# A change to a kernel

A Trainium2 kernel in raw Bass. Each change is traced through the code before it is run; then its result is given, and at the end why.

## The inputs

From the reference program:

~~~python
D_MODEL = 1024
BATCH = 1
SEQ = 256
DEPTH = 4
N_MIXERS = 3
HEAD_DIM = 64
RMS_EPS = 1e-6
NSA_HEADS = 16
NSA_GROUPS = 4
NSA_REP = NSA_HEADS // NSA_GROUPS
NSA_KV = NSA_GROUPS * HEAD_DIM
CMP_BLOCK = 32
CMP_STRIDE = 16
CMP_HIDDEN = 256
SLC_BLOCK = 64
SLC_TOPK = 16
WINDOW = 512
WIN_QBLOCK = 128
NSA_Q_CHUNK = 64
NSA_IN = NSA_HEADS * HEAD_DIM + 6 * NSA_KV + 3 * NSA_HEADS
NSA_SPLITS = [NSA_HEADS * HEAD_DIM + i * NSA_KV for i in range(7)]
MOBA_HEADS = 16
MOBA_BLOCK = 256
MOBA_TOPK = 3
MOBA_Q_CHUNK = 32
CONV_WIDTH = 3
D_FF = -(-8 * D_MODEL // (3 * 256)) * 256
DEPTH_2 = 2
GRID_W = 64
CTX_LEN = 256
Q_BLOCK = 128
ROPE_THETA = 10000.0
LN_EPS = 1e-5
D_FF_2 = 4 * D_MODEL
MLA_HEADS = 8
MLA_Q_RANK = 512
MLA_KV_RANK = 256
MLA_NOPE = 128
MLA_ROPE = 64
MLA_V = 128
NA_HEADS = 16
NA_HEAD_DIM = D_MODEL // NA_HEADS
NA_WIN_ROWS = 8
NA_WIN_COLS = 16
GQA_HEAD_DIM = 128
GQA_Q_HEADS = D_MODEL // GQA_HEAD_DIM
GQA_KV_HEADS = GQA_Q_HEADS // 4
def setup_inputs(seed=0):
    out = dict(first_inputs(seed))
    for name, value in second_inputs(seed + 1).items():
        if name != "x":
            out[name + "_2"] = value
    return out
def setup_inputs(seed=0):
    import zlib
    import numpy as np
    out = dict(_drawn_inputs(seed))
    spreads = {}
    factors = {'norm_final': 3.011,
     'nsa_cmp_pos_k': 6.396,
     'mla_q_norm_2': 8.0,
     'mla_kv_norm_2': 8.0,
     'na_b_qkv_2': 8.0,
     'na_rpb_2': 8.0}
    for name, (base, spread) in spreads.items():
        noise = np.random.default_rng([zlib.crc32(name.encode()), seed]).standard_normal(out[name].shape)
        drawn = base * np.exp(spread * noise) if base else spread * noise
        out[name] = __import__('jax').numpy.asarray(drawn.astype(out[name].dtype))
    for name, factor in factors.items():
        out[name] = (out[name] * factor).astype(out[name].dtype)
    return out
~~~

## The kernel

This version passes the check below. Parts that the changes do not touch are left out, as marked.

~~~python
from contextlib import ExitStack
import concourse.bass as bass
from concourse import mybir
from concourse.alu_op_type import AluOpType as ALU
import numpy as np
ACT = mybir.ActivationFunctionType
F32 = mybir.dt.float32
F32R = mybir.dt.float32r
AX_X = mybir.AxisListType.X
P = 128
D = 1024
S = 256
KD = D // P
HD = 64
GROUPS, REP, HEADS = 4, 4, 16
KV = GROUPS * HD
CMP_BLOCK, CMP_STRIDE, CMP_HIDDEN = 32, 16, 256
# ... lines 18 to 34 left out
CTX = slice(0, S)
ALL = slice(0, 2 * S)
TILES = 16
UC = TILES * P
HALF_FT = FT // 2
SMALL_UNIT = 2 * P + 2 * HD + KD * 3 * HEADS
PROGRAM = [("nsa", 0), ("ffn", 0), ("moba", 0), ("ffn", 1), ("conv", 0), ("ffn", 2), ("nsa", 1), ("ffn", 3),
           ("enter", 0), ("mla", 0), ("mlp", 0), ("na", 0), ("mlp", 1)]
WIDTHS = {
    "nsa": [UC] * 13 + [SMALL_UNIT] + [UC] * 5,
# ... lines 45 to 52 left out
UNIT_WIDTHS = [w for stage, _ in PROGRAM for w in WIDTHS[stage]]
U = len(UNIT_WIDTHS)
SLOTS = 3
# ... lines 56 to 61 left out
def _stream():
    units = [(stage, arg, j) for stage, arg in PROGRAM for j in range(len(WIDTHS[stage]))]
    stream, ada = [("weights", n) for n in range(SLOTS)], 0
    for u in range(U):
        if u + SLOTS < U:
            stream.append(("weights", u + SLOTS))
        if u + 1 < U:
            stage, arg, j = units[u + 1]
            many = int(j in ADA_AT.get(stage, ()))
            if stage == "mlp":
                many = ADA_MLP[arg][j]
            for _ in range(many):
                stream.append(("ada", ada))
# ... lines 75 to 80 stand in the diff
_at = 0
for _name, _width in [
    ("norm_mix", 4 * KD), ("rms_eps", 1), ("ident", P), ("ones", P), ("norm_ffn", 4 * KD), ("norm_final", KD), ("ada_b", MOD_TILES),
    ("ln1_g", 2 * KD), ("ln1_b", 2 * KD), ("ln2_g", 2 * KD), ("ln2_b", 2 * KD), ("q_norm", QR), ("kv_norm", KR),
    ("na_bq", KD), ("na_bk", KD), ("conv_w", 3 * KD), ("pos", 2 * 2 * CMP_BLOCK // 2), ("ln_eps", 1),
# ... lines 86 to 104 left out
def halves(width):
    cut = -(-width // (2 * P)) * P
    return slice(0, cut), slice(cut, width)
def program(nc, weights, small, x_t, c_rows, ctx_t, na_bias, na_bv, out_t):
    with ExitStack() as ctx:
        def sem(name):
            return ctx.enter_context(nc.semaphore(name))
        def sb(name, shape, dt=F32):
            return ctx.enter_context(nc.sbuf_tensor(name, shape, dt))
        w_hi = sb("w_hi", [P, SLOTS, UC], F32R)
        w_lo_at = nc.sbuf_base
        w_lo = sb("w_lo", [P, SLOTS, UC], F32R)
# ... lines 117 to 141 left out
        sums = sb("sums", [P, 4, 4])
# ... lines 143 to 162 left out
        ps = ctx.enter_context(nc.psum_tensor("ps", [P, 8, 512], F32))
# ... lines 164 to 172 left out
        CMP_SUM = (5, 6)
        MEAN, TOK, SPREAD = 4, 5, 6
        STREAM_BANKS = [(4, 5, 5), (7, 6, 6)]
        def col(name, i=0, n=1):
            return sm[:, SMALL[name].start + i:SMALL[name].start + i + n]
# ... lines 178 to 186 stand in the diff
        ada_sum, c_late_ready = sem("ada_sum"), sem("c_late_ready")
        res_sq, res_acc, sum_done = sem("res_sq"), sem("res_acc"), sem("sum_done")
        std_ready = sem("std_ready")
        ln = {e: sem(f"ln_{e}") for e in ("pair", "shift", "squared", "added", "summed", "mean", "totals", "var", "std",
                                          "recip", "spread")}
        recip_ready, spread_done = sem("recip_ready"), sem("spread_done")
        centered, x_norm = sem("centered"), sem("x_norm")
        normed, norm_hi, operand = sem("normed"), sem("norm_hi"), sem("operand")
        hid_f, hid_h, hid_ready = sem("hid_f"), sem("hid_h"), sem("hid_ready")
        low_copied, gate_scaled, silu_done = sem("low_copied"), sem("gate_scaled"), sem("silu_done")
        dve_step, act_step = sem("dve_step"), sem("act_step")
# ... lines 198 to 205 stand in the diff
        low = {e: sem(f"low_{e}") for e in ("squared", "totals", "std", "recip", "spread")}
        low_high = {e: sem(f"low_high_{e}") for e in ("q", "k", "pe")}
        low_split = {e: sem(f"low_split_{e}") for e in ("q", "k", "pe")}
        na_high = {e: sem(f"na_high_{e}") for e in "qk"}
        na_split = {e: sem(f"na_split_{e}") for e in "qk"}
        bias_loaded = [sem(f"bias_loaded{i}") for i in range(4)]
        plain_high, plain_ready, rows_ready = sem("plain_high"), sem("plain_ready"), sem("rows_ready")
        plain_scaled, plain_relu = sem("plain_scaled"), sem("plain_relu")
        bv_loaded, stored, x_final, x_shared = sem("bv_loaded"), sem("stored"), sem("x_final"), sem("x_shared")
        def wait(eng, s, n):
            if n > 0:
                eng.wait_ge(s, n)
        def raw(u, c):
            return w_raw[:, u % SLOTS, c]
        def unit(cnt, rings, banks=None):
            u, made = cnt.next("unit"), []
            for j, ring in enumerate(rings):
                p = cnt.next(ring)
                last = j == len(rings) - 1
                made.append((banks[j] if banks else BANK[ring] + p % 2, p,
                             (unit_done, u + 1) if last else (mid_ready, cnt.next("mid") + 1)))
# ... lines 227 to 237 left out
        def tail(cnt):
            units, made = [cnt.next("unit") for _ in range(2)], []
            for c in (CTX, LAT):
                for i, ring in enumerate("DA"):
                    for m in range(2):
                        p = cnt.next(ring)
                        ends = c == LAT and m == 1
                        made.append(dict(c=c, u=units[i], m=m, k=4 + 2 * i + m, ring=ring, p=p, bank=BANK[ring] + p % 2,
                                         ready=(unit_done, units[i] + 1) if ends else (mid_ready, cnt.next("mid") + 1)))
# ... lines 247 to 249 left out
        def causal_pair(tile, q_tile, k_tile, v_of, first, last, gate_at=None, cmp=None):
# ... lines 251 to 341 left out
        NB = 2 * 16 * GROUPS * CS
        blk_n = blk_f.rearrange("p (n c) -> p n c", c=GROUPS * CS)
        blk = hid_hi[:, 0:2 * NB]
        blk_hi, blk_lo = (blk.rearrange("p (n x c) -> p n x c", x=2, c=GROUPS * CS)[:, :, x, :] for x in range(2))
# ... lines 346 to 354 left out
        gates_t = t_ring[0:3 * HEADS, 0, 0:S]
# ... lines 356 to 385 left out
        def _(sp):
            def load(at):
                kind, n = STREAM[at]
                width = STREAM_WIDTHS[at]
                src = weights[:, at * UC:at * UC + width]
                if kind == "ada":
                    wait(sp, ada_sum, 4 + 2 * (n - 1))
                    if n == ADA_EARLY:
                        sp.wait_ge(att["mla0"]["o_ready"], MLA_H)
                    if n == MOD_LAST:
# ... lines 396 to 403 stand in the diff
                tiles = slice(KD // 2 * h, KD // 2 * (h + 1))
                sp.dma_start(X[:, tiles, LAT], x_rows[:, tiles]).then_inc(x_loaded[h], 16)
            for at in range(1, len(STREAM)):
                load(at)
            out = out_t.rearrange("(k p) t -> p k t", p=P)
            for h in range(4):
                tiles = slice(2 * h, 2 * h + 2)
                sp.wait_ge(x_final, min(tiles.stop, END_SHARED))
                wait(sp, x_shared, tiles.stop - END_SHARED)
                sp.dma_start(out[:, tiles, :], X[:, tiles, LAT]).then_inc(stored, 16)
            sp.wait_ge(stored, 64)
        @block.tensor
        def _(pe):
            cnt = Counts()
            n = dict(tile=0, hid=0, ln=0, chain=0, squares=0, res=0, recip=0, unit=None, fresh=None)
            def mm(out, stationary, moving, start, stop):
                return nc.tensor.matmul(out, stationary, moving, start=start, stop=stop)
# ... lines 421 to 423 left out
            def weights_at(c):
                u = n["unit"]
                if u is not None and c.stop > halves(UNIT_WIDTHS[u])[0].stop:
                    wait(pe, lo_split, 2 * u + 2)
                    n["unit"] = None
            def wide_high(out, slot, tile, x, start, stop):
                c = slice(tile * P, tile * P + P)
                weights_at(c)
                return mm(out, w_hi[:, slot, c], x[2], start, stop)
            def wide_lows(out, slot, tile, xs):
                for k, x in enumerate(xs):
                    c = slice((tile + k) * P, (tile + k) * P + P)
                    weights_at(c)
                    last = mm(out[:, S:2 * S], w_lo[:, slot, c], x[0], False, False)
                return last
            def wide_highs(out, slot, tile, xs, start, stop):
                for k, x in enumerate(xs):
                    last = wide_high(out, slot, tile + k, x, start and k == 0, stop and k == len(xs) - 1)
                return last
            def wide_group(out, slot, tile, xs):
                wide_highs(out, slot, tile, xs[:-1], True, False)
                wide_lows(out, slot, tile, xs)
                return wide_high(out, slot, tile + len(xs) - 1, xs[-1], False, True)
            def fm_tile(out, slot, tile, x, start, stop):
                c = slice(tile * P, tile * P + P)
                weights_at(c)
                xh, xl = x
                mm(out, w_hi[:, slot, c], xh, start, False)
                mm(out, w_hi[:, slot, c], xl, False, False)
                return mm(out, w_lo[:, slot, c], xh, False, stop)
            def fm(out, slot, tile, xs, start=True, stop=True, tile_at=None):
                for k, x in enumerate(xs):
                    if tile_at:
                        tile_at(k)
                    last = fm_tile(out, slot, tile + k, x, start and k == 0, stop and k == len(xs) - 1)
                return last
            def tm(out, slot, cols, xs):
                for k, (xh, xl) in enumerate(xs):
                    c = cols(k)
                    weights_at(c)
                    mm(out, xh, w_hi[:, slot, c], k == 0, False)
                    mm(out, xl, w_hi[:, slot, c], False, False)
                    last = mm(out, xh, w_lo[:, slot, c], False, k == len(xs) - 1)
# ... lines 467 to 473 left out
            def fm_unit(rings, xs, tile_at=None, each=False, between=None):
                u, made = start_unit(rings)
                T = xs[0][0].shape[-1]
                tile_at = tile_at or operand_at
                if (each or n["fresh"] is not None) and len(rings) == 2:
                    for j in range(2):
                        start_product(rings[j], made[j][1])
                    for k, x in enumerate(xs):
                        tile_at(k)
                        for j, (bank, p, (ready, _)) in enumerate(made):
                            last = fm_tile(ps[:, bank, 0:T], u % SLOTS, j * len(xs) + k, x, k == 0, k == len(xs) - 1)
                            if k == len(xs) - 1:
                                last.then_inc(ready, 1)
                        if between:
                            between(k)
                    return
                for j, (bank, p, (ready, _)) in enumerate(made):
# ... lines 491 to 496 stand in the diff
                    last_unit["unit"], last_unit["made"] = start_unit("D" * tiles)
                for tt in tokens:
                    bank, p, (ready, _) = last_unit["made"][tt]
                    start_product("D", p)
                    tm(ps[:, bank, 0:KV], last_unit["unit"] % SLOTS, lambda k: slice(k * KV, (k + 1) * KV), raw_tokens(tt)).then_inc(ready, 1)
            def tm_unit(xs_of, halves, width, ncols):
                u, made = start_unit("D" * len(halves))
                for (bank, p, (ready, _)), (tt, c0) in zip(made, halves):
                    start_product("D", p)
                    tm(ps[:, bank, 0:ncols], u % SLOTS, lambda k: slice(k * width + c0, k * width + c0 + ncols),
# ... lines 507 to 511 left out
            def residual_sums():
                n["res"] += KD
                pe.wait_ge(res_acc, n["res"])
                for j in range(S // P):
                    last = mm(ps[:, STAT, j:j + 1], sq_sum[:, j * P:(j + 1) * P], ones[:, 0:1], True, True)
                last.then_inc(sum_done, 1)
            def residual_spread():
                n["recip"] += 1
                pe.wait_ge(recip_ready, n["recip"])
                for j in range(S // P):
                    last = mm(ps[:, STAT, j * P:(j + 1) * P], stat[:, j:j + 1].to_broadcast([P, P]), ident, True, True)
# ... lines 523 to 539 left out
            def pairs(rings, xs, units):
                for _ in range(units):
                    fm_unit(rings, xs)
            def out_units(src, tile_ready, between=None, begun=0, many=4, first="D"):
                for i in range(begun, many):
                    fm_unit(2 * ("D" if i else first), src, None if i else lambda k: pe.wait_ge(tile_ready, k + 1), i == 0,
                            between if i == 1 else None)
            def shift_mean(T):
                pe.wait_ge(ln["pair"], n["ln"] + 1)
                mm(ps[:, STAT, 0:T], ones, ln_sum[:, 0:T], True, True).then_inc(ln["shift"], 1)
            def layer_mean(c, bank):
                pe.wait_ge(ln["summed"], n["chain"])
                mm(ps[:, bank, 0:c.stop - c.start], ones, ln_sum[:, c], True, True).then_inc(ln["mean"], 1)
            def layer_totals(c, tok_bank, many):
# ... lines 554 to 556 left out
                for j in tokens:
                    at = c.start + j * P
                    mm(ps[:, tok_bank, j:j + 1], ln_sum[:, at:at + P], ones[:, 0:1], True, True)
                pe.wait_ge(ln["added"], n["squares"])
                for j in tokens:
                    at = c.start + j * P
                    last = mm(ps[:, tok_bank, 4 + j:5 + j], ln_sq[:, at:at + P], ones[:, 0:1], True, True)
                last.then_inc(ln["totals"], 1)
            def layer_spread(first, many, bank, at):
                pe.wait_ge(ln["recip"], n["chain"])
                for j in range(many):
                    last = mm(ps[:, bank, at + j * P:at + (j + 1) * P], ln_stat[:, 2, first + j:first + j + 1].to_broadcast([P, P]),
# ... lines 569 to 583 left out
            def layer_tail(src):
# ... lines 585 to 588 left out
                for q in made:
# ... lines 590 to 592 left out
                    xs = src(q["c"])
                    for k in range(KD):
                        last = fm_tile(ps[:, q["bank"], 0:S], q["u"] % SLOTS, q["m"] * KD + k, xs[k], k == 0, k == KD - 1)
# ... lines 596 to 602 left out
            def attention(name, src, last_values):
# ... lines 604 to 639 left out
                for i in range(N + 2):
                    if i == 1:
                        last_values()
                    if i < N:
                        wait(pe, a["s_taken"], 2 * i - 2)
                        both = items[2 * i:2 * i + 2]
                        for c in range(len(both[0]["scores"])):
# ... lines 647 to 650 left out
                            for t in range(3):
                                for e in range(2):
                                    cols, _, positions = both[e]["scores"][c]
                                    last = mm(ps[:, MLA_S[(2 * i + e) % 4], cols], *positions[t], False, t == 2)
# ... lines 655 to 667 left out
            def pair_scores(name, i, banks):
                heads = ITEMS[name][i]["heads"]
                for c in range(len(heads[0]["scores"])):
                    many = len(heads[0]["scores"][c][1])
                    for t in range(many):
                        for e in range(2):
                            cols, terms = heads[e]["scores"][c]
                            last = mm(ps[:, banks[e], cols], *terms[t], t == 0, t == many - 1)
# ... lines 676 to 693 left out
                        last = nc.tensor.matmul(ps[half(e), o, q], v, moving, start=it["first"] and j == 0,
                                                stop=j == many - 1, skip_group_check=True)
                last.then_inc(att[name]["pv_done"], 1)
            def pair_attention(name, src, beside, begun=0, behind=None):
# ... lines 698 to 700 left out
                def out_part(tiles):
# ... lines 702 to 706 left out
                    for k in tiles:
                        pe.wait_ge(a["o_ready"], k + 1)
                        for j, (bank, p, (ready, _)) in enumerate(out["made"]):
                            last = fm_tile(ps[:, bank, 0:S], out["unit"] % SLOTS, j * KD + k, src[k], k == 0, k == KD - 1)
# ... lines 711 to 739 left out
            def keep_warm(many):
                for _ in range(many):
                    mm(ps[:, WARM_BANK, :], still[:, 0:P], still, True, True)
            def run_nsa(j):
# ... lines 744 to 755 left out
                def values_unit():
                    u, made = start_unit("DD")
                    for tt, (bank, p, (ready, _)) in enumerate(made):
                        start_product("D", p)
                        tm(ps[:, bank, 0:KV], u % SLOTS, lambda k: slice(k * KV, (k + 1) * KV), raw_tokens(tt)).then_inc(ready, 1)
# ... lines 761 to 767 stand in the diff
                            last = mm(ps[:, GEL_BANK, (2 * kv + m) * N:(2 * kv + m + 1) * N], gel_raw[:, c:c + P], fold[:, :], True, True)
                    last.then_inc(nsa[j]["gelu_t"], 1)
# ... lines 770 to 776 stand in the diff
                        weights_at(c)
# ... lines 778 to 784 stand in the diff
                    last.then_inc(unit_done, 1)
                for kv in range(2):
                    for h in range(2):
                        compress(kv, h)
                        if (kv, h) != (1, 1):
# ... lines 790 to 794 left out
                def gates(ks):
                    for k in ks:
# ... lines 797 to 800 left out
                        mm(out, w_hi[:, u % SLOTS, c], xh, k == 0, False)
                        mm(out, w_hi[:, u % SLOTS, c], xl, False, False)
                        last = mm(out, w_lo[:, u % SLOTS, c], xh, False, k == KD - 1)
# ... lines 804 to 808 left out
                                    vg_lo[:, (m * GROUPS + g) * P:(m * GROUPS + g + 1) * P]) for m in range(2)])
                    return last
                def compressed_scores(b):
                    for t in range(2 * REP):
                        c = (b * 2 * REP + t) * 2 * CS
# ... lines 814 to 825 stand in the diff
                compressed_values((2, 3)).then_inc(v_ready, 1)
                pe.wait_ge(taken["A"], gp + 1)
                pair_scores(f"nsa{j}", 0, PAIR_S[0])
                for tt in range(2):
                    last = nc.tensor.transpose(ps[:, GATE_BANK, tt * 3 * HEADS:(tt + 1) * 3 * HEADS], gates_t[:, tt * P:(tt + 1) * P],
                                               ident[0:3 * HEADS, 0:3 * HEADS])
                last.then_inc(nsa[j]["gates_t"], 1)
                compressed_scores(0)
                window = {}
                def value_piece(tt, piece):
# ... lines 836 to 841 left out
                    for k in range(many * piece, many * (piece + 1)):
# ... lines 843 to 846 left out
                        mm(out, xh, w_hi[:, at, c], k == 0, False)
                        mm(out, xl, w_hi[:, at, c], False, False)
                        last = mm(out, xh, w_lo[:, at, c], False, k == KD - 1)
# ... lines 850 to 852 left out
                compressed_scores(1).then_inc(nsa[j]["cmp_scores"], 1)
                def beside(i):
                    if i == 0:
                        value_piece(0, 1)
                        pe.wait_ge(nsa[j]["cmp_added"], 4 * (j + 1))
                        pair_scores(f"nsa{j}", 1, PAIR_S[1])
                        value_piece(1, 0)
                    if i == 2:
                        pe.wait_ge(nsa[j]["gates"], j + 1)
                    if i == 3:
                        pe.wait_ge(nsa[j]["cmp_t_taken"], 2)
                        drained()
                def behind(i):
                    if i == 2:
                        turned = att[f"nsa{j}"]["t_taken"]
                        value_piece(1, 1)
                        pe.wait_ge(nsa[j]["cmp_p"], j + 1)
# ... lines 870 to 875 left out
                        last.then_inc(nsa[j]["cmp_t"], 1)
                a = parts(a_hi, a_lo)
                pair_attention(f"nsa{j}", a, beside, 2, behind)
                out_units(a, None, begun=1)
            def run_moba(_):
                operands()
                m = att["moba0"]
                xs = parts(a_hi, a_lo, CTX)
                src = parts(a_hi, a_lo)
# ... lines 885 to 896 left out
                def value_part(u, h, tt, p):
                    begin(u)
                    bank, many = BANK["A"] + p % 2, KD // 2
                    for k, (xh, xl) in enumerate(raw_tokens(tt)[many * h:many * (h + 1)]):
                        c = slice(2 * k * KV, 2 * (k + 1) * KV)
                        weights_at(c)
                        mm(ps[:, bank, :], xh, w_hi[:, u % SLOTS, c], h == 0 and k == 0, False)
                        mm(ps[:, bank, :], xl, w_hi[:, u % SLOTS, c], False, False)
                        last = mm(ps[:, bank, :], xh, w_lo[:, u % SLOTS, c], False, h == 1 and k == many - 1)
                    return last
                def upper_values():
# ... lines 908 to 912 left out
                    last.then_inc(unit_done, 1)
                def lower_values():
                    u, made = unit(cnt, "AA")
                    for tt, (_, p, (ready, _)) in enumerate(made):
# ... lines 917 to 919 left out
                def queries_keys(between=None, ring="A"):
                    fm_unit(2 * ring, xs, between=between)
# ... lines 922 to 971 left out
            def gate_up(j, xs):
                u, made = unit(cnt, "AD", pair_banks(j))
                begin(u)
                if j == 0:
# ... lines 976 to 981 left out
                    for m, (bank, p, (ready, _)) in enumerate(made):
                        wide_lows(ps[:, bank, :], u % SLOTS, m * KD, xs)
                        wide_high(ps[:, bank, :], u % SLOTS, m * KD + KD - 1, xs[-1], False, True).then_inc(ready, 1)
# ... lines 985 to 987 left out
                for m, (bank, p, (ready, _)) in enumerate(made):
                    wide_group(ps[:, bank, :], u % SLOTS, m * KD, xs).then_inc(ready, 1)
            def run_ffn(i):
# ... lines 991 to 1002 left out
                def down_half(u, bank, h):
                    begin(u)
                    xs = [(hid_hi[:, f * S:(f + 1) * S], hid_lo[:, f * S:(f + 1) * S], hid_both[:, :, f * S:(f + 1) * S])
# ... lines 1006 to 1010 left out
                    wide_highs(ps[:, bank, :], u % SLOTS, cut, xs[cut:], False, h == 1).then_inc(unit_done, 1)
# ... lines 1012 to 1028 left out
            def by_stream(rings, hooks):
                units = [unit(cnt, r) for r in rings]
                for c in (CTX, LAT):
                    xs = parts(a_hi, a_lo, c)
# ... lines 1033 to 1171 left out
            run = dict(nsa=run_nsa, ffn=run_ffn, moba=run_moba, conv=run_conv, enter=run_enter, mla=run_mla, mlp=run_mlp, na=run_na)
            for stage_name, arg in PROGRAM:
                run[stage_name](arg)
        @block.scalar
        def _(act):
            cnt = Counts()
            n = dict(std=0, sum=0, tile=0, normed=0, ln=0, chain=0, squares=0, norm=0, low=0, step=0)
            def step(ins):
# ... lines 1180 to 1191 stand in the diff
                if u + 2 < U:
                    split(u + 2)
            def next_unit(rings):
                return unit(cnt, rings)
            def drain(dst, made, rows=slice(0, P), func=None, ring="A", **kw):
                bank, p, (ready, count) = made
                wait(act, ready, count)
                src = ps[rows, bank, 0:dst.free_size()]
                if len(dst.shape) == 3:
                    src = src.rearrange("p (a b) -> p a b", a=dst.shape[1])
                nc.scalar.activation(dst, src, func or ACT.Copy, **kw).then_inc(taken[ring], 1)
            def high_tile(dst, src):
# ... lines 1204 to 1206 left out
                nc.scalar.copy(dst, src).then_inc(norm_hi, 1)
# ... lines 1208 to 1392 left out
            def run_nsa(j):
# ... lines 1394 to 1413 left out
                for e in range(2):
                    act.dma_start(q_spare[half(1 - e), :, e, :],
                                  k_sb[half(e), 4:6, :].rearrange("p a (b t) -> p (a b) t", b=2)).then_inc(s["shifted"], 16)
                skip("AA", 2)
                def blocks_high(kv):
                    act.wait_ge(s["blocks"], kv + 3)
                    nc.scalar.copy(blk_hi[:, 16 * kv:16 * kv + 16, :], blk_n[:, 16 * kv:16 * kv + 16, :]).then_inc(s["blocks_hi"], 1)
                def sums_out(kv, u):
                    act.wait_ge(unit_done, u + 1)
                    nc.scalar.copy(gel_raw[:, kv * CMP_HIDDEN:(kv + 1) * CMP_HIDDEN], ps[:, CMP_SUM[kv], 0:CMP_HIDDEN]
                                   ).then_inc(s["gelu_raw"], 1)
# ... lines 1425 to 1438 left out
                act.wait_ge(s["gelu_t"], j + 1)
                nc.scalar.activation(gel, ps[:, GEL_BANK, 0:4 * GROUPS * CS], ACT.Gelu_apprx_tanh).then_inc(s["gelu"], 1)
# ... lines 1441 to 1451 left out
                nc.scalar.copy(gates_t, ps[0:3 * HEADS, bank, 0:S]).then_inc(taken["A"], 1)
                ahead(u)
                act.wait_ge(s["gates_t"], j + 1)
# ... lines 1455 to 1457 left out
                ins.then_inc(s["gates"], 1)
# ... lines 1459 to 1469 left out
                def beside(i):
                    if i == 0:
                        act.wait_ge(s["cmp_shifted"], j + 1)
                        nc.scalar.activation(cmp_s, cmp_s, ACT.Exp, scale=HD ** -0.5).then_inc(s["cmp_exp"], 1)
                    if i == 1:
                        window_values(0)
                def behind(i):
                    if i == 1:
                        window_values(1)
                        act.wait_ge(s["cmp_t"], j + 1)
                        for b in range(2):
                            nc.scalar.copy(v_sb[:, 2, b * 512:(b + 1) * 512], ps[:, PAIR_T[b], :]).then_inc(s["cmp_t_taken"], 1)
# ... lines 1482 to 1774 left out
        def _(dve):
# ... lines 1776 to 1785 left out
            def split(u):
                for j, c in enumerate(halves(UNIT_WIDTHS[u])):
                    wait(dve, hi_split, 2 * u + j + 1)
                    minus(w_lo[:, u % SLOTS, c], raw(u, c), w_hi[:, u % SLOTS, c]).then_inc(lo_split, 1)
# ... lines 1790 to 1872 left out
            def layer_begins(res, cols, T, r0, first="D", split_ahead=True):
                total = ln_sum[:, 0:T]
                def residual(k, m, ring="D"):
                    bank = ready(m)
                    for c, s_ in HALVES if cols == ALL else [(LAT, 0)]:
                        src = ps[:, bank, c] if cols == ALL else ps[:, bank, 0:S]
                        last = v.scalar_tensor_tensor(X[:, k, c], src, mods(*res, k, s_), X[:, k, c], ALU.mult, ALU.add)
                    last.then_inc(taken[ring], 1)
                def shifted(k):
# ... lines 1882 to 1891 left out
                for q in range(2):
                    shifted(q).then_inc(centered, 1)
                dve.wait_ge(taken["D"], made[0][1] + 1)
                shifted(2).then_inc(centered, 1)
                residual(3, made[1])
                dve.wait_ge(taken["D"], made[1][1] + 1)
                shifted(3).then_inc(centered, 1)
# ... lines 1899 to 1920 left out
            def layer_units(res, cols, T, then=None, first="D"):
# ... lines 1922 to 1925 left out
                residual, shifted = layer_begins(res, cols, T, r0, first, False)
# ... lines 1927 to 1992 left out
            def split_half(u, j):
                wait(dve, hi_split, 2 * u + j + 1)
                c = halves(UNIT_WIDTHS[u])[j]
                minus(w_lo[:, u % SLOTS, c], raw(u, c), w_hi[:, u % SLOTS, c]).then_inc(lo_split, 1)
            def stream_layer(res, first="D"):
# ... lines 1998 to 2001 left out
                _, shifted = layer_begins(res, ALL, 2 * S, r0, first)
# ... lines 2003 to 2010 left out
                    v.scalar_tensor_tensor(x, ps[:, q["bank"], 0:S], mods(*res, q["k"], int(q["c"] == CTX)), x, ALU.mult, ALU.add
                                           ).then_inc(taken[q["ring"]], 1)
# ... lines 2013 to 2110 left out
            def pair_normalize(name, b):
# ... lines 2112 to 2117 left out
                if g is not None:
                    sync()
                    both = recip[:, b % 4, :].rearrange("p (e r) -> p e r", e=2)
                    step(v.tensor_tensor(both, both, gate[:, :, g:g + REP + 1:REP].rearrange("p r e -> p e r"), ALU.mult))
                sync()
                for e in range(2):
                    for r, (c, _) in enumerate(rows):
# ... lines 2125 to 2148 left out
            def attention(name):
# ... lines 2150 to 2152 left out
                for i in range(N + 2):
                    if i < N:
# ... lines 2155 to 2157 left out
                        for x in range(2 * i, 2 * i + 2):
                            for r, (c, mask) in enumerate(items[x]["rows"]):
# ... lines 2160 to 2162 left out
                        for x in range(2 * i, 2 * i + 2):
                            w = len(items[x]["rows"])
                            dve.wait_ge(a["exp_done"], x + 1)
                            step(v.reciprocal(recip[:, x % 4, 0:w], sums[:, x % 4, 0:w]))
                            sync()
                            for r, (c, _) in enumerate(items[x]["rows"]):
# ... lines 2169 to 2176 left out
            def values(rings, unit_col, width, add=None):
                u, made = next_unit(rings)
                evict_values(range(len(made)), made, unit_col, width, add)
                ahead(u)
            def evict_values(tokens, made, unit_col, width, add=None):
                for tt in tokens:
                    m = made[tt]
                    bank = ready(m)
                    dst = v_sb[:, tt, unit_col:unit_col + width]
                    if add is None:
                        ins = v.tensor_scalar(dst, ps[:, bank, 0:width], stat[:, tt:tt + 1], None, ALU.mult)
                    else:
                        ins = v.tensor_tensor(dst, ps[:, bank, 0:width], add, ALU.add)
                    ins.then_inc(taken["D"], 1)
            def run_nsa(j):
                s = nsa[j]
# ... lines 2193 to 2207 left out
                blocks = blk_f.rearrange("p (kv l g c) -> p kv l g c", kv=2, l=16, g=GROUPS)
                step(v.memset(blk_f.rearrange("p (n c) -> p n c", c=CS)[:, :, N_CMP:CS], 0.0))
                def add_positions(kv, shifted, pars=(0, 1)):
                    for par in pars:
                        pos = sm[half(par), SMALL["pos"].start + (j * 2 + kv) * 16:SMALL["pos"].start + (j * 2 + kv) * 16 + 16]
                        for pair in range(2):
                            e = 1 - par if shifted else par
                            g = 2 * pair + e
                            if shifted:
                                src = q_sb[half(par), kv * GROUPS + g, S:2 * S]
                            else:
                                src = k_sb[half(par), 4 + kv, pair * S:(pair + 1) * S]
                            src = src.rearrange("p (c o) -> p c o", o=CMP_STRIDE)
                            for late in range(2):
                                at = src[:, late:late + N_CMP, par:CMP_STRIDE:2].rearrange("p c l -> p l c")
                                ps_ = pos[:, late * 8:late * 8 + 8].unsqueeze(2).to_broadcast([HD, 8, N_CMP])
                                ins = v.tensor_tensor(blocks[half(par), kv, late * 8:late * 8 + 8, g, 0:N_CMP], at, ps_, ALU.add)
                    if pars[-1] == 1:
                        ins.then_inc(s["blocks"], 1)
                def keys(br):
# ... lines 2228 to 2234 stand in the diff
                def unit_around(dst, between, ring="A"):
                    u, made = next_unit(2 * ring)
                    scaled(made[0], dst(0), ring)
                    between(u)
                    scaled(made[1], dst(1), ring)
                    ahead(u)
                def first_positions(kv):
                    dve.wait_ge(taken["AD"[kv]], before[kv] + 2)
                    add_positions(kv, False)
                def moved_positions(kv):
                    dve.wait_ge(s["shifted"], 32)
                    add_positions(kv, True)
# ... lines 2247 to 2266 left out
                skip("")
                ahead(keys(0))
                step(v.memset(vg_lo.bitcast(F32), 0.0))
                skip("")
# ... lines 2271 to 2277 stand in the diff
                values_unit, made = next_unit("DD")
# ... lines 2279 to 2285 stand in the diff
                minus(kg_lo, k_gel, kg_hi).then_inc(s["gelu_ready"], 1)
                rep = [gel[:, (2 + m) * N:(3 + m) * N].rearrange("p (g c) -> p g c", g=GROUPS).unsqueeze(2)
                       .to_broadcast([P, GROUPS, REP, CS]) for m in range(2)]
                for m in range(2):
# ... lines 2290 to 2293 left out
                ins.then_inc(s["gelu_ready"], 1)
# ... lines 2295 to 2302 left out
                pair_reduce(f"nsa{j}", 0, PAIR_S[0])
                dve.wait_ge(s["cmp_scores"], j + 1)
                rows3 = cmp_s.rearrange("p (n c) -> p n c", c=CS)
                for b in range(2):
                    mask = sm[:, SMALL["cmp_mask"].start + b * CS:SMALL["cmp_mask"].start + (b + 1) * CS]
                    mask = mask.unsqueeze(1).unsqueeze(1).to_broadcast([P, 2, REP, CS])
                    for e in range(2):
# ... lines 2310 to 2312 left out
                        v.tensor_tensor(to, of, mask, ALU.add).then_inc(s["cmp_added"], 1)
                dve.wait_ge(s["cmp_added"], 4 * (j + 1))
                step(v.tensor_reduce(cmp_max[:, :], rows3, AX_X, ALU.max))
                sync()
                v.tensor_tensor(rows3, rows3, cmp_max[:, :].unsqueeze(2).to_broadcast([P, 2 * HEADS, CS]), ALU.subtract
                                ).then_inc(s["cmp_shifted"], 1)
                u, _ = next_unit("DD")
                def beside(i):
                    if i != 1:
                        return
                    dve.wait_ge(s["cmp_exp"], j + 1)
# ... lines 2324 to 2332 left out
                    v.tensor_tensor(p_cmp.rearrange("p (n c) -> p n c", c=32)[:, :, 0:CS], rows3,
                                    cmp_sum[:, :].unsqueeze(2).to_broadcast([P, 2 * HEADS, CS]), ALU.mult).then_inc(s["cmp_p"], 1)
                pair_attention(f"nsa{j}", u + 2, beside, begun=1)
# ... lines 2336 to 2434 left out
            def run_ffn(i):
# ... lines 2436 to 2445 left out
                def gate_up(j):
                    u, made = unit(cnt, "AD", pair_banks(j))
                    h = cnt.next("hid")
                    both, y = gate_up_slot[j % 2], t_ring[:, h % 2, 0:S]
                    low_part()
                    v.tensor_tensor(both, ps[:, made[0][0]:made[1][0] + 1, 0:S], low_slot, ALU.add).then_inc(taken["A"], 1)
                    dve.wait_ge(taken["A"], made[0][1] + 1)
                    v.tensor_tensor(both[:, 0], both[:, 0], r_row[:, :], ALU.mult).then_inc(gate_scaled, 1)
# ... lines 2454 to 2456 left out
                    v.tensor_tensor(y, both[:, 0], both[:, 1], ALU.mult).then_inc(taken["D"], 1)
# ... lines 2458 to 2914 left out
    for at, (kind, _) in enumerate(STREAM):
# ... lines 2916 to 2933 left out
~~~

## The check

Each version is built for the chip and then run in the instruction-level simulator with its race detector on. The run must end, and the outputs must be finite and agree with the reference within bounds. A version can fail by a data race, a semaphore race, a deadlock, NaN or inf, wrong values, a read of memory that it has not written, or a refusal by the build. The simulator fills memory that was never written with NaN and refuses most reads of bytes that still belong to an earlier tile. The race detector takes semaphore waits and drains, with what follows from them, as order. Queue order serves between TensorE's matmuls and transposes, except in the row-tile case below; on another engine it does not order a compute instruction's write after an earlier compute instruction's read, whatever the distance. It also counts as data races, when nothing orders them, two engines on one PSUM bank and 32-partition quadrant, reads included; two matmuls from different row tiles of one tiling mode into one bank and quadrant; and two Pool instructions in which different Q7 cores both read or both write the same 16 partitions, the cores being counted from each operand's start partition. A wait on an engine's compute instruction covers its earlier compute instructions. Most reads of SBUF or PSUM bytes last written under another tensor's name are refused, padding included.

## Change 1, to the kernel above

~~~diff
--- before.py
+++ after.py
@@ -75,6 +75,9 @@
                 ada += 1
     return stream, ada
 STREAM, ADA_UNITS = _stream()
+NSA_FREED = range(2, 11)
+HALF_FREED = [n for n, (stage, j) in enumerate((stage, j) for stage, _ in PROGRAM for j in range(len(WIDTHS[stage])))
+              if stage == "nsa" and j in NSA_FREED]
 STREAM_WIDTHS = [UNIT_WIDTHS[n] if kind == "weights" else D for kind, n in STREAM]
 assert ADA_UNITS == MOD_TILES
 SMALL = {}
@@ -178,9 +181,10 @@
         ident, ones = col("ident", 0, P), col("ones", 0, P)
         warm = sem("warm")
         small_loaded, rest_loaded, x_loaded = sem("small_loaded"), sem("rest_loaded"), [sem("x_loaded0"), sem("x_loaded1")]
-        landed = [sem(f"landed{i}") for i in range(SLOTS)]
+        landed = [[sem(f"landed{i}_{h}") for h in range(2)] for i in range(SLOTS)]
         hi_split, lo_split = sem("hi_split"), sem("lo_split")
         unit_done = sem("unit_done")
+        half_free = sem("half_free")
         mid_ready = sem("mid_ready")
         taken = {r: sem(f"taken_{r}") for r in "ADE"}
         c_loaded, c_late_loaded, ada_landed = sem("c_loaded"), sem("c_late_loaded"), [sem("ada_landed0"), sem("ada_landed1")]
@@ -198,8 +202,9 @@
         att = {n: {e: sem(f"{n}_{e}") for e in ("s_ready", "s_taken", "exp_done", "p_ready", "t_ready",
                                                 "t_taken", "pv_done", "o_hi", "o_ready")}
                for n in ("nsa0", "nsa1", "moba0", "mla0", "na0")}
-        nsa_once = {e: sem(e) for e in ("gelu_t", "gates_t", "gates", "cmp_scores", "cmp_added", "cmp_shifted", "cmp_exp", "cmp_p", "cmp_t")}
-        nsa = [{e: sem(f"{e}{j}") for e in ("shifted", "blocks", "blocks_hi", "blocks_ready", "gelu_raw", "gelu", "gelu_ready", "cmp_t_taken")} | nsa_once
+        nsa_once = {e: sem(e) for e in ("gelu_t", "gates_t", "gates", "cmp_scores", "cmp_added", "cmp_shifted", "cmp_exp", "cmp_p", "cmp_t",
+                                     "blocks_hi", "blocks_ready", "gelu_raw", "gelu", "gelu_ready")}
+        nsa = [{e: sem(f"{e}{j}") for e in ("shifted", "blocks", "cmp_t_taken")} | nsa_once
                for j in range(2)]
         conv_hi, conv_ready = sem("conv_hi"), sem("conv_ready")
         ctx_loaded, rope_ready, mods_ready = sem("ctx_loaded"), sem("rope_ready"), sem("mods_ready")
@@ -396,8 +401,12 @@
                         sp.wait_ge(att["na0"]["s_taken"], len(ITEMS["na0"]))
                     sp.dma_start(ada_w[:, n % 2, 0:width], src).then_inc(ada_landed[n % 2], 16)
                 else:
-                    wait(sp, unit_done, n - SLOTS + 1)
-                    sp.dma_start(raw(n, slice(0, width)), src).then_inc(landed[n % SLOTS], 16)
+                    for h, c in enumerate(halves(width)):
+                        if h == 0 and n - SLOTS in HALF_FREED:
+                            sp.wait_ge(half_free, HALF_FREED.index(n - SLOTS) + 1)
+                        else:
+                            wait(sp, unit_done, n - SLOTS + 1)
+                        sp.dma_start(raw(n, c), src[:, c]).then_inc(landed[n % SLOTS][h], 16)
             load(0)
             x_rows = x_t.rearrange("(k p) t -> p k t", p=P)
             for h in range(2):
@@ -491,6 +500,11 @@
                     start_product(rings[j], p)
                     if j and between:
                         between()
+                    if j and u in HALF_FREED:
+                        first = fm_tile(ps[:, bank, 0:T], u % SLOTS, len(xs), xs[0], True, False)
+                        first.then_inc(half_free, 1)
+                        fm(ps[:, bank, 0:T], u % SLOTS, len(xs) + 1, xs[1:], False).then_inc(ready, 1)
+                        continue
                     fm(ps[:, bank, 0:T], u % SLOTS, j * len(xs), xs, tile_at=None if j else tile_at).then_inc(ready, 1)
             def value_part(last_unit, tiles, tokens):
                 if not last_unit:
@@ -761,7 +775,7 @@
                         if tt == 0:
                             folded()
                 def folded():
-                    pe.wait_ge(nsa[j]["gelu_raw"], 2)
+                    pe.wait_ge(nsa[j]["gelu_raw"], 2 * j + 2)
                     for kv in range(2):
                         for m in range(2):
                             c = kv * CMP_HIDDEN + m * P
@@ -770,7 +784,7 @@
                 def compress(kv, h):
                     u, _ = unit(cnt, "")
                     begin(u)
-                    pe.wait_ge(nsa[j]["blocks_ready"], kv + 1)
+                    pe.wait_ge(nsa[j]["blocks_ready"], 2 * j + kv + 1)
                     for l in range(8):
                         at = (kv * 16 + h * 8 + l) * 2 * N
                         c = slice(l * CMP_HIDDEN, (l + 1) * CMP_HIDDEN)
@@ -778,7 +792,9 @@
                         both, high = ps[:, CMP_SUM[kv], 0:CMP_HIDDEN], ps[0:N, CMP_SUM[kv], 0:CMP_HIDDEN]
                         ends = h == 1 and l == 7
                         if not ends:
-                            mm(both, blk[:, at:at + 2 * N], w_hi[:, u % SLOTS, c], h == 0 and l == 0, False)
+                            sums = mm(both, blk[:, at:at + 2 * N], w_hi[:, u % SLOTS, c], h == 0 and l == 0, False)
+                            if l == 4 and u in HALF_FREED:
+                                sums.then_inc(half_free, 1)
                         last = nc.tensor.matmul(high, blk[:, at:at + N], w_lo[:, u % SLOTS, c], start=False, stop=False, skip_group_check=True)
                         if ends:
                             last = mm(both, blk[:, at:at + 2 * N], w_hi[:, u % SLOTS, c], False, True)
@@ -814,12 +830,12 @@
                         last = mm(ps[:, CMP_BANK, c:c + 2 * CS], q_sb[:, t, b * P:(b + 1) * P], k_cmp[:, t // REP, :], True, True)
                     return last
                 gates(range(0, 4))
-                pe.wait_ge(nsa[j]["gelu_ready"], 1)
+                pe.wait_ge(nsa[j]["gelu_ready"], 2 * j + 1)
                 start_product("A", kp)
                 fm(ps[:, kb, 0:WIDE], u % SLOTS, 0, [(wide(kg_hi, m), wide(kg_lo, m)) for m in range(2)]
                    ).then_inc(k_ready, 1)
                 gates((4, 5))
-                pe.wait_ge(nsa[j]["gelu_ready"], 2)
+                pe.wait_ge(nsa[j]["gelu_ready"], 2 * j + 2)
                 start_product("D", vp)
                 compressed_values((0, 1))
                 gates((6, 7)).then_inc(g_ready, 1)
@@ -1180,12 +1196,11 @@
                 ins.then_inc(act_step, 1)
                 n["step"] += 1
             def split(u):
-                wait(act, landed[u % SLOTS], 16 * (u // SLOTS + 1))
-                for c in halves(UNIT_WIDTHS[u]):
+                for h, c in enumerate(halves(UNIT_WIDTHS[u])):
+                    wait(act, landed[u % SLOTS][h], 16 * (u // SLOTS + 1))
                     nc.scalar.copy(w_hi[:, u % SLOTS, c], raw(u, c)).then_inc(hi_split, 1)
             def split_half(u, j):
-                if j == 0:
-                    wait(act, landed[u % SLOTS], 16 * (u // SLOTS + 1))
+                wait(act, landed[u % SLOTS][j], 16 * (u // SLOTS + 1))
                 c = halves(UNIT_WIDTHS[u])[j]
                 nc.scalar.copy(w_hi[:, u % SLOTS, c], raw(u, c)).then_inc(hi_split, 1)
             def ahead(u):
@@ -2228,7 +2243,7 @@
                     return scaled_unit(lambda pair: k_sb[:, 2 * br + pair, 0:S])
                 def blocks_low(kv):
                     c = slice(16 * kv, 16 * kv + 16)
-                    dve.wait_ge(s["blocks_hi"], kv + 1)
+                    dve.wait_ge(s["blocks_hi"], 2 * j + kv + 1)
                     minus(blk_lo[:, c, :], blk_n[:, c, :], blk_hi[:, c, :]).then_inc(s["blocks_ready"], 1)
                 def compressed(kv):
                     return lambda pair: k_sb[:, 4 + kv, pair * S:(pair + 1) * S]
@@ -2271,7 +2286,7 @@
                 ahead(keys(1))
                 step(v.memset(p_cmp, 0.0))
                 skip("")
-                dve.wait_ge(s["blocks_ready"], 2)
+                dve.wait_ge(s["blocks_ready"], 2 * j + 2)
                 step(v.memset(v_sb[:, 3, :], 0.0))
                 if j == 0:
                     step(v.memset(k_cmp[:, :, :], 0.0))
@@ -2279,7 +2294,7 @@
                 evict_values(range(2), made, 0, KV)
                 u, made = next_unit("AAD")
                 N = GROUPS * CS
-                dve.wait_ge(s["gelu"], 1)
+                dve.wait_ge(s["gelu"], j + 1)
                 k_gel = gel[:, 0:2 * N]
                 step(v.tensor_copy(kg_hi, k_gel))
                 sync()
~~~

### Trace

1. The hunks in order.
- `HALF_FREED`: global indices of nsa units with j in 2..10.
- `landed` becomes 3×2 semaphores, and `half_free` is new.
- `blocks_hi`, `blocks_ready`, `gelu_raw`, `gelu` and `gelu_ready` are now shared by both nsa layers.
- SP `load`: two DMAs per unit into `raw(n, c)`. Half 0 waits on `half_free` when n−3 is in `HALF_FREED`, otherwise on `unit_done`.
- PE `fm_unit`, sequential path: product 1 is split, and its first tile increments `half_free`.
- PE waits on `gelu_raw`, `blocks_ready` and `gelu_ready` gain `2 * j`.
- PE `compress`: the `w_hi` matmul at `l == 4` increments `half_free`.
- ACT `split` and `split_half` wait on `landed[slot][h]`.
- DVE waits on `blocks_hi`, `blocks_ready` and `gelu` gain the layer offset.

2. Semaphore count. Added: 3 for `landed` and 1 for `half_free`. Removed: five names go from two copies to one, so 5. The net change is −1, so a set that fitted before still fits. No SBUF or PSUM space changes.

3. The two DMAs. For width 2048, `cut = ceil(2048/256)*128 = 1024`. `SMALL_UNIT = 256+128+8*48 = 768` gives cut 384, with halves 0:384 and 384:768. Each half of each slot has its own semaphore. Unit u = 4 (slot 1) waits `16*(4//3+1) = 32` on `landed[1][h]`, filled by units 1 and 4. Could unit 7's DMA help fill that 32? It follows `half_free` or `unit_done` of unit 4, which follow PE reading unit 4's split, which follows ACT's wait. One DMA per semaphore is in flight, as the Trainium skill's "DMA: Bandwidth & Descriptors" asks for in-flight buffers. The other stage widths are left out; both engines already split those widths with `halves`.

4. Is `w_raw` free when half 0 is overwritten? Lines 117 to 141 are left out, but `w_lo_at = nc.sbuf_base` is taken just before `w_lo` is allocated. The trace therefore takes the strict case, with `w_raw` lying on `w_lo`'s bytes. The DMA for unit u+3, half 0, must then follow three accesses: ACT's copy from `raw(u, half0)`, DVE's `minus` into `w_lo`, and all PE reads of `w_lo[:, slot, 0:1024]`.
- In `fm_unit`, product 0 reads tiles 0..7 when `len(xs)` is 8, which is columns 0..1023.
- `first = fm_tile(..., len(xs), xs[0], True, False)` reads columns 1024..1151. Its `weights_at(c)` has `c.stop = 1152 > 1024` and waits `lo_split >= 2u+2`.
- DVE's two `minus` instructions, and ACT's copies through `hi_split`, therefore precede the increment.
- The increment sits on a matmul. The Trainium skill's "TensorE: Matmul & The Clock Gate" states that matmuls start and end in program order, and the check lets a wait on a PE instruction cover earlier ones.
After this point PE touches only tiles 9..15, so the half is free.

5. Accumulation in the split product. `first` has start True and stop False. `fm(..., len(xs)+1, xs[1:], False)` runs tiles 9..15 with `start and k == 0` False and stop on the last tile. The matmul sequence equals the old `fm`, with `tile_at` None for j = 1 in both. `first` carries only `half_free`, and `ready` is on another matmul.

6. `compress`. `c = slice(l*256, (l+1)*256)`, so l = 0..3 covers columns 0..1023. At l = 4, `weights_at(c)` has stop 1280 and waits `lo_split >= 2u+2`. The incrementing matmul is issued after l = 3's `w_lo` matmul, so every half-0 read precedes it. `ends` needs l = 7, so l = 4 always enters `if not ends`. The name `sums` is local to `compress` and leaves the SBUF `sums` used by DVE untouched.

7. Does each listed unit increment exactly once? SP waits `index + 1`, so 9 increments per layer are needed in unit order. A missing one hangs or misaligns the count.
- The nsa stage has 13 full units, the small unit at j = 13, then 5 more.
- The small unit is the gates/compressed one. `values_unit`, which calls `folded()` and so follows the compress sums, stands before it.
- The DVE tail reads `skip("")`, `keys(0)`, `skip("")`, `keys(1)`, `skip("")`, `next_unit("DD")`, `next_unit("AAD")`. Counted back from 13, values is 12, the last compress 11, keys(1) 10, compress 9, keys(0) 8 and compress 7.
- `if (kv, h) != (1, 1)` places one unit after each of the first three compress calls, which gives compress at 5, 7, 9, 11 and filler units at 6, 8, 10.
- Unit 11 is outside `range(2, 11)` and falls back to `unit_done`.
- Units 2, 3, 4, 6, 8 and 10 must pass through the sequential path of `fm_unit`. The interleaved path runs while `n["fresh"] is not None` or with `each`, and it has no increment.
The calls at lines 744 to 755 and 790 to 794 are left out. The printed counts are consistent with nine increments but do not prove them.

8. SP order and deadlock. For n = 5 (u = 2), SP waits `half_free >= 1`, issues half 0, waits `unit_done >= 3` and issues half 1. For n = 13 (u = 10) it waits 9. Layer 1 runs from 10 to 18. The increment for unit u depends on unit u's loads, which were issued earlier in the stream. The final wait per unit is the old one, so no new cycle forms. ACT's wait for half 1 needs `unit_done >= n-2`, the condition the whole load had before.

9. Half 0 of `w_hi` for unit u+3. ACT writes it after `landed[slot][0]`, which follows `half_free`, which covers PE's reads of `w_hi[:, slot, 0:1024]` for unit u. DVE's read of it in `minus` is covered through `lo_split`. DVE's write of `w_lo` half 0 follows `hi_split` and so the same chain. Half 1 stays behind `unit_done` on all engines. `hi_split` still gets two increments per unit from ACT.

10. Shared semaphores, per layer.
- `blocks_hi`: two ACT increments; DVE waits 1, 2, then 3, 4.
- `blocks_ready`: two DVE increments; PE waits 1, 1, 2, 2, then 3, 3, 4, 4, and DVE waits 2, then 4.
- `gelu_raw`: two from `sums_out`; the wait is 2, then 4.
- `gelu`: one; the wait is 1, then 2.
- `gelu_ready`: two printed DVE increments; the waits are 1, 2, then 3, 4.
Each has a single incrementing engine in the printed lines. `blocks` stays per layer, so `kv + 3` is still right. Could an old wait remain without the offset? It would be met early in layer 1. ACT lines 1425 to 1438 and 1441 to 1451 and DVE lines 2290 to 2293 and 2295 to 2302 are left out; no printed wait lacks the offset.

11. Weighing. No printed line shows a fault. The riskiest new access is the early DMA into `raw(n, half0)`. It is closed by `first.then_inc(half_free, 1)` and the `l == 4` increment, each issued behind the `lo_split >= 2u+2` wait and after the last half-0 read. The remaining risks lie in left-out lines. A listed unit taking a path without the increment would deadlock, and an unadjusted wait on a shared semaphore would race. The forecast is a pass.

Verdict before the run: it passes the check (chance of passing: 77 in 100).

### Result

The version passed the check. It also gave the right result on a Trainium2 chip.

## Why change 1 passed

A near version failed with a data race:

~~~text
RaceCondition: Single-core race (core 0)
WRITE(w_raw_49) without proper synchronization with prior op READ(w_lo) which is PE instruction #6059, but this WRITE is only synchronized with PE instructions through #6056. The current op is SDMA packets on HWDGE queue of SP (qSPDynamicHW) engines 0,1,2,3,4,5,6,7,8,9,10,11,12,13,14,15 (#382 on engine 0).
Prior Instruction I-8345 :  PE Matmult out=[dt.float32@ps_set:[[4096, 128], [1, 256]]] in=[dt.float32r@a_both_set:[[8192, 128], [1, 256]], dt.float32r@w_lo_set+4096:[[6144, 128], [1, 128]]] start_tensor_calc=False stop_tensor_calc=False tile_size=(128, 128) tile_position=(0, 0) 
[cut]
~~~

From that version to this one:

~~~diff
--- before.py
+++ after.py
@@ -794,5 +794,5 @@
                         if not ends:
                             sums = mm(both, blk[:, at:at + 2 * N], w_hi[:, u % SLOTS, c], h == 0 and l == 0, False)
-                            if l == 4:
+                            if l == 4 and u in HALF_FREED:
                                 sums.then_inc(half_free, 1)
                         last = nc.tensor.matmul(high, blk[:, at:at + N], w_lo[:, u % SLOTS, c], start=False, stop=False, skip_group_check=True)
~~~

The change loads half 0 of unit n early, on `sp.wait_ge(half_free, HALF_FREED.index(n - SLOTS) + 1)`. This is safe only if the k-th increment of `half_free` comes from the k-th entry of `HALF_FREED`, after that unit's last PE read of columns 0 to 1023. That rule comes from the code; that a wait on a matmul covers earlier matmuls comes from the check and the Trainium skill's "TensorE: Matmul & The Clock Gate".

`compress` runs four times per nsa layer, and the last call, likely j = 11, lies outside `range(2, 11)`. The guard `if l == 4 and u in HALF_FREED` keeps it silent, so each layer adds 9.

The near version had `if l == 4:`, so layer 0 left the count at 10. Every wait of layer 1 (10 to 18) was then met one increment early, and the first, 10, had been met since layer 0. `wait(sp, unit_done, ...)` no longer guards half 0 of those loads. The message fits: an SP DMA writes `w_raw_49` synchronized with PE only through #6056, while #6059 still reads `w_lo`. So `w_raw` overlaps `w_lo`. The operand `w_lo_set+4096` is slot 2 (2 × 2048), first tile. The unit is likely the first listed one of layer 1; the message does not name it.

The trace in hindsight. Step 7 decided it: nine increments per layer in unit order, with the last compress outside `range(2, 11)`. It did not quote the guard `and u in HALF_FREED` or follow a surplus increment. It weighed only a missing one. Step 7 rested on left-out lines for the unit numbering and the sequential path, and step 4 assumed eight tiles per product and `w_raw` lying on `w_lo`. The near version's message confirms the overlap. The pass settles, for this check, the doubts in steps 7, 10 and 11: no listed unit skips its increment, and no unadjusted wait on a shared semaphore races.

To carry over. When a wait value is an index into a list of units on one running semaphore, count the increments over every call of each incrementing function. Check that calls outside the list add none, since a surplus one releases all later waits a unit early.
